# A change to a kernel

A Trainium2 kernel in Tile. Each change is traced through the code before it is run; then its result is given, and at the end why.

## The inputs

From the reference program:

~~~python
D_MODEL = 1024
BATCH = 1
SEQ = 2048
DEPTH = 1
CTX_LEN = 256
GRID_W = 64
N_DIR = 2
EPS = 1e-6
GLA_HEADS = 4
GLA_VAL = D_MODEL // 2
GLA_KEY = GLA_VAL // 2
GLA_DV = GLA_VAL // GLA_HEADS
GLA_DK = GLA_KEY // GLA_HEADS
GLA_RANK = 16
GLA_TAU = 16.0
GLA_CHUNK = 64
LRU_WIDTH = D_MODEL // 4
LRU_BLOCKS = 4
LRU_BLOCK = LRU_WIDTH // LRU_BLOCKS
LRU_CONV = 4
LRU_C = 8.0
S5_WIDTH = D_MODEL // 4
S5_GROUP = 16
S5_GROUPS = S5_WIDTH // S5_GROUP
S5_STATE = 64
MIX_WIDTH = GLA_VAL + LRU_WIDTH + S5_WIDTH
D_FF = 4 * D_MODEL
IN_COLS = 2 * GLA_KEY + 2 * GLA_VAL + N_DIR * GLA_RANK + 2 * LRU_WIDTH + S5_WIDTH
kernel_name = "hybrid_gla_rglru_s5_prefix_dit"
~~~

The reference program's inputs, by name, type and shape:

~~~text
x: float32 [1, 2048, 1024]
c: float32 [1, 1024]
ctx: float32 [1, 256, 1024]
c_ctx: float32 [1024]
w_mod: float32 [1, 1024, 6144]
b_mod: float32 [1, 6144]
norm1: float32 [1, 1024]
norm2: float32 [1, 1024]
w_in: float32 [1, 1024, 2336]
gla_up_w: float32 [1, 2, 16, 256]
gla_up_b: float32 [1, 2, 256]
gla_norm: float32 [1, 512]
lru_conv_w: float32 [1, 2, 4, 256]
lru_conv_b: float32 [1, 2, 256]
lru_wa: float32 [1, 2, 4, 64, 64]
lru_ba: float32 [1, 2, 256]
lru_wx: float32 [1, 2, 4, 64, 64]
lru_bx: float32 [1, 2, 256]
lru_lambda: float32 [1, 2, 256]
s5_lam_re: float32 [1, 2, 16, 64]
s5_lam_im: float32 [1, 2, 16, 64]
s5_log_dt: float32 [1, 2, 16]
s5_b_re: float32 [1, 2, 16, 64, 16]
s5_b_im: float32 [1, 2, 16, 64, 16]
s5_c_re: float32 [1, 2, 16, 16, 64]
s5_c_im: float32 [1, 2, 16, 16, 64]
s5_d: float32 [1, 256]
s5_glu_w: float32 [1, 256, 256]
s5_glu_b: float32 [1, 256]
w_out: float32 [1, 1024, 1024]
w_ff1: float32 [1, 1024, 4096]
w_ff2: float32 [1, 4096, 1024]
final_norm: float32 [1024]
~~~

## The kernel

This version passes the check below. Parts that the changes do not touch are left out, as marked.

~~~python
import math
from contextlib import ExitStack
import concourse.bass as bass
import concourse.tile as tile
from concourse import mybir
from concourse._compat import with_exitstack
F32 = mybir.dt.float32
F32R = mybir.dt.float32r
I32 = mybir.dt.int32
AF = mybir.ActivationFunctionType
OP = mybir.AluOpType
PSUM = bass.MemoryType.PSUM
DRAM = bass.MemoryType.DRAM
P = 128
D = 1024
KT = 8
SEQ = 2048
CTX = 256
EPS = 1e-6
HEADS = 4
NS = 16
T8 = 8
T16 = 16
NCH = SEQ // T16
CCH = CTX // T16
NP = T16 + 2
XSZ = 1312
PKW = 1408
NCOL = NCH + 2 * CCH
FFT = 32
XS, YS, ZS, WT, EV = 6, 4, 8, 11, 3
WA, WB, HB, LB = (2, 2, 3), (3, 5, 5), 3, 3
HP = 1500
WP = 1500
EP, AHEAD = 100, 1
NP2, RB, MB, XB, OW, MF, LI, GR = 300, 2, 1, 1, 2, 5000, 3, 4
RX, RY, RZ, RM, RO, RO3, XR = 3.0, 0.8, 4.0, 8.0, 1.1, 0.7, 0.3
SEG = 512
READY = (4, 5)
KEPT = ()
PV = {}
_n = 0
for _name, _w in (("bmod", 48), ("norm1", 8), ("norm2", 8), ("fnorm", 8), ("gnorm", 4),
                  ("convw", 16), ("convb", 4), ("ba", 4), ("bx", 4), ("lam", 4), ("s5d", 2), ("glub", 2),
                  ("sgn", 1)):
    PV[_name] = _n
    _n += _w
NPV = _n
COLS = ["su0", "su1", "lx0", "lx1", "k0", "k1", "q0", "q1", "gg0", "gg1", "gg2", "gg3", "lg0", "lg1"]
WIDX = {n: i for i, n in enumerate(COLS)}
VN = 272
class Streams:
    def __init__(self, tc):
        self.tc = tc
        self.done = set()
        self.live = []
        self.tm = 0.0
    def add(self, gen, ratio=1.0):
        self.live.append([gen, ratio, self.tm, None])
# ... lines 60 to 90 left out
    def drain(self):
        while self.live:
            assert self.step(None), [x[3] for x in self.live]
def chain(*gens):
    for g in gens:
        yield from g
@with_exitstack
def hybrid_block(ctx: ExitStack, tc: tile.TileContext, xT, ctxT, cc, cct, wmodA, wmodT, pv, win, wva, wvb, upw, lrini, lruw, s5v, gluw,
                 wout, w1, w2, cst, out, dbg=None):
    nc = tc.nc
    V, A, G, T, S = nc.vector, nc.scalar, nc.gpsimd, nc.tensor, nc.sync
    st = Streams(tc)
    done = st.done
    wv = (wva, wvb)
    consts = ctx.enter_context(tc.tile_pool(name="consts", bufs=1))
    psum = ctx.enter_context(tc.tile_pool(name="psum", bufs=1, space=PSUM))
    dram = ctx.enter_context(tc.tile_pool(name="dram", bufs=1, space=DRAM))
    def acc_tile():
        return psum.tile([P, 512], F32, name="acc", tag="acc", bufs=2)
    def sa_tile():
        return psum.tile([P, 512], F32, name="sa", tag="sa", bufs=3)
    def sb_tile():
        return psum.tile([P, 512], F32, name="sb", tag="sb", bufs=2)
    def mm_tile():
        return psum.tile([P, 512], F32, name="mm", tag="mm")
    side_tile = sa_tile
    def f32(ap):
        return ap.bitcast(F32)
    sites = [0]
    def ln_exp():
        sites[0] += 1
        if sites[0] not in KEPT:
            tc.keep_in_program_order(A.preload_act_table_set("natural_log_exp_and_others"))
    def next_act(*args, **kw):
        tc.keep_in_program_order(A.activation(*args, **kw))
    pvt = consts.tile([P, NPV], F32, name="pvt")
    S.dma_start(pvt, pv)
    def col(name, i=0, n=1):
        return pvt[:, PV[name] + i:PV[name] + i + n]
    ones = consts.tile([P, P], F32, name="ones")
    V.memset(ones, 1.0)
    epst = consts.tile([P, 2], F32, name="epst")
    V.memset(epst[:, 0:1], EPS)
    V.memset(epst[:, 1:2], 1e-33)
    ident = consts.tile([P, P], F32, name="ident")
    modl = consts.tile([P, 48], F32, name="modl")
    modc = consts.tile([P, 16], F32, name="modc")
    gsc1 = consts.tile([P, 16], F32, name="gsc1")
    gsc2 = consts.tile([P, 8], F32, name="gsc2")
    segs = ["c", 0, 1, 2, 3]
    def seg_n(s):
        return CTX if s == "c" else SEG
    su_l = dram.tile([T8, 256, 4, 64], F32, name="su_l")
    su_c = dram.tile([T8, 256, CTX // T8], F32, name="su_c")
    lx_l = dram.tile([256, SEQ + 6], F32, name="lx_l")
    lx_c = dram.tile([256, CTX + 6], F32, name="lx_c")
    lrt_l = dram.tile([48, SEQ + 1], F32, name="lrt_l")
    lrt_c = dram.tile([48, CTX + 1], F32, name="lrt_c")
    k_d = {s: dram.tile([256, seg_n(s)], F32, name=f"k_{s}") for s in segs}
    v_d = {s: dram.tile([seg_n(s), 512], F32, name=f"v_{s}") for s in segs}
    q_d = {s: dram.tile([256, SEG], F32, name=f"q_{s}") for s in range(4)}
    gg_d = {s: dram.tile([512, SEG], F32, name=f"gg_{s}") for s in range(4)}
    lg_d = {s: dram.tile([256, SEG], F32, name=f"lg_{s}") for s in range(4)}
    hf_d = {s: dram.tile([256, SEG], F32, name=f"hf_{s}") for s in range(4)}
    lr_d = {s: dram.tile([256, SEG], F32, name=f"lru_{s}") for s in range(4)}
    y_d = [dram.tile([T8, P, 4, 64], F32, name=f"y_{i}") for i in range(2)]
    pk_d = dram.tile([NS, P, PKW], F32, name="pk_d")
    tb_d = dram.tile([NS, P, 2 * NCOL], F32, name="tb_d")
    NB = 18
    qq_d = dram.tile([8, P, 1024], F32, name="qq_d")
    kk_d = dram.tile([8, P, 1024], F32, name="kk_d")
    ds_d = dram.tile([NB, 64, 512], F32, name="ds_d")
    sf_d = dram.tile([16, 64, 512], F32, name="sf_d")
    bs_d = dram.tile([64, 512], F32, name="bs_d")
# ... lines 165 to 171 left out
    gl = side_cm.enter_context(tc.tile_pool(name="gl", bufs=1, side="right"))
    side = side_cm.enter_context(tc.tile_pool(name="side", bufs=1, side="right"))
    def slots(tag, size, bufs):
        def w(*shape, rows=P, dtype=F32):
            n = 1
            for d_ in shape:
                n *= d_
            t = side.tile([P, size], dtype, name=tag, tag=tag, bufs=bufs)[0:rows, 0:n]
            if len(shape) == 2:
                t = t.rearrange("p (a b) -> p a b", b=shape[1])
            elif len(shape) == 3:
                t = t.rearrange("p (a b c) -> p a b c", b=shape[1], c=shape[2])
            elif len(shape) == 4:
                t = t.rearrange("p (a b c d) -> p a b c d", b=shape[1], c=shape[2], d=shape[3])
            return t
        return w
    w = slots("w", XSZ, XS)
    wg = slots("wg", 1024, YS)
    wl = slots("wl", 515, ZS)
    mid = ctx.enter_context(tc.tile_pool(name="mid", bufs=1))
    big = ctx.enter_context(tc.tile_pool(name="big", bufs=1))
    def big_pair():
        return [big.tile([P, KT, SEG], F32R, name=n, tag=n, bufs=2) for n in ("hH", "hL")]
    ip_cm = ExitStack()
    ip = ip_cm.enter_context(tc.tile_pool(name="ip", bufs=1))
    S.dma_start(ident, cst[:, 0:P])
    ct_ = consts.tile([P, KT, 2], F32, name="ct_")
    csg = ip.tile([P, KT, 2], F32, name="csg", tag="ev", bufs=EV)
    cbl = ip.tile([P, D], F32, name="cbl")
    def silu_c():
        S.dma_start(cbl, bass.AP(tensor=cc.tensor, offset=cc.offset, ap=[[0, P], [1, D]]))
        sgm = ip.tile([P, D], F32, name="sgm", tag="wm", bufs=MB)
        A.activation(sgm, cbl, AF.Sigmoid)
        V.tensor_tensor(cbl, cbl, sgm, OP.mult)
    def mod_first():
        wm = []
        with tc.high_priority(MF):
            S.dma_start(ct_, cct)
            for i in range(4):
                t = big.tile([P, 2, 2 * D], F32, name="wm", tag=("hH", "hL")[i % 2], bufs=2)
                for j in range(2):
                    k = 2 * i + j
                    S.dma_start(t[:, j, :], wmodA[k * P:(k + 1) * P, :])
                wm.append(t)
            A.activation(csg, ct_, AF.Sigmoid)
            V.tensor_tensor(ct_, ct_, csg, OP.mult)
        ms = [sa_tile(), sa_tile(), sb_tile(), sb_tile()]
        for k in range(KT):
            for j in range(4):
                T.matmul(ms[j][0:2, :], ct_[:, k, :], wm[k // 2][:, k % 2, j * 512:(j + 1) * 512], start=k == 0, stop=k == KT - 1)
        pt = acc_tile()[:, 0:32].rearrange("p (a b) -> p a b", b=2)
        for j in range(4):
            e = ip.tile([2, 512], F32, name="me", tag="ev", bufs=EV)
            A.copy(e, ms[j][0:2, :])
            for i in range(4):
                T.transpose(pt[:, 4 * j + i, :], e[:, i * P:(i + 1) * P], ident[0:2, 0:2])
        V.tensor_tensor(modl[:, 0:16], pt[:, :, 0], col("bmod", 0, 16), OP.add)
        V.tensor_tensor(modc, pt[:, :, 1], col("bmod", 0, 16), OP.add)
        V.scalar_tensor_tensor(gsc1[:, 0:8], modl[:, 8:16], 1.0, col("norm1", 0, 8), OP.add, OP.mult)
        V.scalar_tensor_tensor(gsc1[:, 8:16], modc[:, 8:16], 1.0, col("norm1", 0, 8), OP.add, OP.mult)
    def mod_rest(pool, j0, j1, tag="wm", bufs=MB):
        for j in range(j0, j1):
            wm = pool.tile([P, D], F32, name="wm", tag=tag, bufs=bufs)
            S.dma_start(wm, wmodT[(j - 16) * P:(j - 15) * P, :])
            V.scalar_tensor_tensor(wm, wm, 1.0, cbl, OP.mult, OP.mult, accum_out=modl[:, j:j + 1])
            V.tensor_tensor(modl[:, j:j + 1], modl[:, j:j + 1], col("bmod", j), OP.add)
            yield 1.2
        done.add("mod")
    def hprep(pool, src, t0, n, hH, hL, gsc, sh):
        x = pool.tile([P, KT, n], F32, name="x", tag="x", bufs=XB)
        S.dma_start(x, src[:, t0:t0 + n].rearrange("(k p) t -> p k t", p=P))
        a, sq = (pool.tile([P, KT // 2, n], F32, name=q, tag=q) for q in ("ssum", "sq"))
        for k, q in ((0, a), (4, sq)):
            A.activation(q, x[:, k:k + 4, :], AF.Square)
        V.tensor_tensor(a, a, sq, OP.add)
        for k in (2, 1):
            V.tensor_tensor(a[:, 0:k, :], a[:, 0:k, :], a[:, k:2 * k, :], OP.add)
        ps = mm_tile()[:, :n]
        T.matmul(ps, ones, a[:, 0, :], start=True, stop=True)
        r = a[:, 1, :]
        A.activation(r, ps, AF.Ln, scale=1.0 / D, bias=epst[:, 0:1])
        A.activation(r, r, AF.Exp, scale=-0.5)
        low = set()
        for k in range(KT):
            V.scalar_tensor_tensor(x[:, k, :], x[:, k, :], gsc[:, k:k + 1], r, OP.mult, OP.mult)
            A.activation(hH[:, k, :], x[:, k, :], AF.Identity, bias=sh[:, k:k + 1])
            for q in range(KT if k == KT - 1 else k - LI + 1):
                if q not in low:
                    low.add(q)
                    V.scalar_tensor_tensor(hL[:, q, :], x[:, q, :], sh[:, q:q + 1], f32(hH[:, q, :]), OP.add, OP.subtract)
    def wsplit(pool, src, shape, tag, bufs, parts=None):
        n = 1
        for d_ in shape:
            n *= d_
        raw = pool.tile([P, n], F32, name=tag + "R", tag=tag + "R", bufs=bufs[0])
        H, L = parts or [pool.tile([P] + shape, F32R, name=tag + q, tag=tag + q, bufs=b) for q, b in zip("HL", bufs[1:])]
        Hf, Lf = (t if len(shape) == 1 else t.rearrange("p a b -> p (a b)") for t in (H, L))
        S.dma_start(raw, src)
        A.copy(Hf, raw)
        V.tensor_tensor(Lf, raw, f32(Hf), OP.subtract)
        return H, L
    def mm3(acc, wH, wL, hH, hL, first, last):
        T.matmul(acc, wH, hH, start=first, stop=False)
        T.matmul(acc, wH, hL, start=False, stop=False)
        T.matmul(acc, wL, hH, start=False, stop=last)
    def evac(acc, n):
        e = ip.tile([P, SEG], F32, name="ev", tag="ev", bufs=EV)[:, :n]
        A.copy(e, acc)
        return e
    def put(name, s, acc):
# ... lines 282 to 284 left out
        if kind == "su":
            if s == "c":
                e = ip.tile([P, SEG], F32, name="evc", tag="ev", bufs=EV)[:, :n]
                e = e.rearrange("p (s c) -> p s c", s=T8)
                A.copy(e, acc[:, :n].rearrange("p (c s) -> p s c", s=T8))
                G.dma_start(su_c[:, rows, :].rearrange("s c t -> c s t"), e)
            else:
# ... lines 292 to 295 left out
        if kind == "lx":
            dst = lx_c if s == "c" else lx_l
            t0 = 3 if s == "c" else 3 + s * SEG
            G.dma_start(dst[rows, t0:t0 + n], e)
            return
        dst = {"k": k_d, "q": q_d, "gg": gg_d, "lg": lg_d}[kind]
        G.dma_start(dst[s][rows, :], e)
    hh = {}
    def h_of(s):
        n = seg_n(s)
        hH, hL = (t[:, :, :n] for t in big_pair())
        hh[s] = (hH, hL)
        src, t0 = (ctxT, 0) if s == "c" else (xT, s * SEG)
        gsc, sh = (gsc1[:, 8:16], modc[:, 0:8]) if s == "c" else (gsc1[:, 0:8], modl[:, 0:8])
        with tc.high_priority(HP):
            for t in range(0, n, 256):
                hprep(ip, src, t0 + t, 256, hH[:, :, t:t + 256], hL[:, :, t:t + 256], gsc, sh)
    def v_cols(c, chunks):
        with tc.high_priority(WP):
            ws = [wsplit(ip, wv[c][:, j * 4 * VN:(j + 1) * 4 * VN], [4, VN], "w", WA) for j in range(2)]
        for s in chunks:
            hH, hL = hh[s]
            nb = seg_n(s) // P
            pt = mm_tile()[:16, :nb * P]
            for b in range(nb):
                acc = acc_tile()[:, :VN]
                sl = slice(b * P, (b + 1) * P)
                for k in range(KT):
                    wH, wL = ws[k // 4]
                    mm3(acc, hH[:, k, sl], hL[:, k, sl], wH[:, k % 4, :], wL[:, k % 4, :], k == 0, k == KT - 1)
                with tc.high_priority(WP):
                    ev = evac(acc, VN)
                    S.dma_start(v_d[s][sl, c * 256:(c + 1) * 256], ev[:, 0:256])
                if b:
                    T.transpose(*last, ident)
                last = pt[:, sl], ev[:, 256:272]
                yield 2.8
            T.transpose(*last, ident)
            le = ip.tile([P, SEG], F32, name="ev", tag="ev", bufs=EV)[:16, :nb * P]
            A.copy(le, pt)
            dst, t0 = (lrt_c, 0) if s == "c" else (lrt_l, s * SEG)
            S.dma_start(dst[32 * c:32 * c + 16, t0 + c:t0 + c + nb * P], le)
            done.add(f"v{c}_{s}")
    def in_proj(plan):
        for names, chunks in plan:
# ... lines 341 to 344 left out
            for name in names.split():
# ... lines 346 to 350 left out
                for s in chunks:
                    hH, hL = hh[s]
                    acc = acc_tile()[:, :seg_n(s)]
                    for k in range(KT):
                        mm3(acc, wH[:, k, :], wL[:, k, :], hH[:, k, :], hL[:, k, :], k == 0, k == KT - 1)
                        if k % GR == GR - 1 and k < KT - 1:
                            yield (5.2 if s != "c" else 2.6) * GR / KT
                    with tc.high_priority(WP):
                        put(name, s, acc)
                    done.add(f"{name}_{s}")
                    yield (5.2 if s != "c" else 2.6) * GR / KT
    lwt = mid.tile([P, 8, P], F32, name="lwt")
    nsp = consts.tile([P, 4], F32, name="nsp")
    hend = consts.tile([P, 4], F32, name="hend")
    def lru_init():
        S.dma_start(lwt, lruw)
        z, e, u = w(4), w(4), w(4)
        lam = col("lam", 0, 4)
        A.activation(z, lam, AF.Abs)
        A.activation(e, z, AF.Exp, scale=-1.0)
        V.tensor_scalar(u, e, 1.0, None, OP.add)
        A.activation(z, u, AF.Ln)
        V.scalar_tensor_tensor(u, u, -1.0, e, OP.add, OP.subtract)
        V.tensor_tensor(z, z, u, OP.subtract)
        V.tensor_scalar(e, lam, -1.0, 0.0, OP.mult, OP.max)
        V.tensor_tensor(z, z, e, OP.add)
        V.tensor_scalar(nsp, z, -4.0, None, OP.mult)
        V.tensor_scalar(hb, col("ba", 0, 8), 0.5, None, OP.mult)
    hb = consts.tile([P, 8], F32, name="hb")
    def lru(d, order, wl=wl):
        for s in order:
            n = seg_n(s)
# ... lines 383 to 388 left out
            for ss in need:
                for ct in range(2):
                    yield f"lx{ct}_{ss}"
            src, t0 = (lx_c, 0) if s == "c" else (lx_l, s * SEG)
            t0 += 3 * d
            cts = range(2)
            ms = [d * 2 + ct for ct in cts]
            xw, y, r, i = ([wl(n + 3) for ct in cts] for _ in range(4))
            def tap(ct, k):
                o = k if d == 0 else 3 - k
                return xw[ct][:, o:o + n], col("convw", ms[ct] * 4 + k)
            for ct in cts:
                S.dma_start(xw[ct], src[ct * P:(ct + 1) * P, t0:t0 + n + 3])
            y, r, i = ([t[:, :n] for t in q] for q in (y, r, i))
            th = y
# ... lines 404 to 446 left out
    rho = gl.tile([P, 16], F32, name="rho")
    def s5_params():
        sv, keep1, keep2, keep3, tmp = w(48 + 512), w(1312), w(1232), w(4 * NP * 16 - 64), w(1184)
        def part(t, o, *shape):
            n = 1
            for d_ in shape:
                n *= d_
            t = t[:, o:o + n]
            return t.rearrange("p (a b) -> p a b", b=shape[1]) if len(shape) == 2 else t.rearrange(
                "p (a b c) -> p a b c", b=shape[1], c=shape[2])
# ... lines 457 to 463 left out
        B = [t[:, i:i + 256].rearrange("p (g h) -> p g h", h=16) for t, i in ((sv, 48), (sv, 304), (cmat, 0), (cmat, 256))]
        cnt = [0, 0]
        def t16():
            cnt[0] += 1
            return tmps[:, cnt[0] - 1, :]
        MAGIC = 12582912.0
# ... lines 470 to 552 left out
            def top(a):
                return a[:, m:m + 1, :].to_broadcast([P, n, 16])
# ... lines 555 to 558 left out
        for _ in range(3):
# ... lines 560 to 582 left out
        def bc(a):
            return a.unsqueeze(2).to_broadcast([P, 16, 16])
# ... lines 585 to 600 left out
    NG = 2
    def s5_prep(b):
        g0 = b * NG
        gs = slice(g0, g0 + NG)
        cmul = s5["cmul"]
        (ser, sei), (sfr, sfi) = s5["se"], s5["sf"]
        (br, bi), (bur, bui), (cr, ci) = s5["b"], s5["bu"], s5["c"]
        ee, tt = w(2 * NG, NP, 16), w(2 * NG, NP, 16)
        er, en, t1, t2 = ee[:, 0:NG], ee[:, NG:], tt[:, 0:NG], tt[:, NG:]
        def cb_(a, n):
            return a[:, gs, :].unsqueeze(2).to_broadcast([P, NG, n, 16])
        def sb_(a, n):
            return a.rearrange("p j g -> p g j")[:, gs, :].unsqueeze(3).to_broadcast([P, NG, n, 16])
        cmul(er, en, cb_(cr, NP), cb_(ci, NP), sb_(ser, NP), sb_(sei, NP), (t1, t2), neg_i=True)
        yield 4
        ff_ = w(2 * NG, T16, 16)
        fr, fi = ff_[:, 0:NG], ff_[:, NG:]
        cmul(fr, fi, cb_(bur, T16), cb_(bui, T16), sb_(sfr, T16), sb_(sfi, T16), (t1[:, :, 0:T16, :], t2[:, :, 0:T16, :]))
        bm = w(2 * NG, 2, P)
        for j, f in enumerate((fr, fi)):
            pt = side_tile().rearrange("p (a m) -> p a m", a=4)
            for g in range(NG):
                for i in range(2):
                    T.transpose(pt[:, g * 2 + i, :], f[:, g, i * 8:(i + 1) * 8, :].rearrange("p a b -> p (a b)"), ident)
            for g in range(NG):
                A.copy(bm[:, 2 * g + j], pt[:, 2 * g:2 * g + 2, :])
        yield 4
        W = T16 * 16
        kp = [side_tile()[:16, :NG * W].rearrange("p (g m) -> p g m", g=NG) for _ in range(2)]
        for g in range(NG):
            for d, (rows, sl) in enumerate(((slice(0, 64), slice(0, T16)), (slice(64, 128), slice(2, NP)))):
                o = kp[d][:, g, :]
                T.matmul(o, br[rows, g0 + g, :], er[rows, g, sl, :].rearrange("p a b -> p (a b)"), start=True, stop=False)
                T.matmul(o, bi[rows, g0 + g, :], en[rows, g, sl, :].rearrange("p a b -> p (a b)"), start=False, stop=True)
        rs = w(NG, 2 * W - 16, rows=16)
        A.copy(rs[:, :, 0:W], kp[1])
        A.copy(rs[:, :, W:2 * W - 16], kp[0][:, :, 16:W])
        V.tensor_tensor(rs[:, :, W - 16:W], rs[:, :, W - 16:W], kp[0][:, :, 0:16], OP.add)
        for s in range(T8):
            S.dma_start(pk_d[gs, s * 16:(s + 1) * 16, 1024:1408].rearrange("g h m -> h g m"),
                        rs[:, :, (7 - s) * 16:(7 - s) * 16 + 384])
        S.dma_start(pk_d[gs, :, 512:1024].rearrange("g p m -> p g m"), bm.rearrange("p (g j) i m -> p g (j i m)", g=NG))
        for j, e in enumerate((er, en)):
            S.dma_start(pk_d[gs, :, j * W:(j + 1) * W].rearrange("g p m -> p g m"),
                        e[:, :, 1:1 + T16, :].rearrange("p g a b -> p g (a b)"))
        yield 2
# ... lines 647 to 657 left out
            def stp(a):
                return a[:, k, gs].unsqueeze(2).to_broadcast([P, n, wd])
# ... lines 660 to 692 left out
        def both(a):
            return a.unsqueeze(1).to_broadcast([P, 2, a.shape[1]])
# ... lines 695 to 718 left out
        py = side_tile()[:, :2 * NCH]
# ... lines 720 to 733 left out
    upt = gl.tile([48, 512], F32, name="upt")
    sc16 = gl.tile([P, 2], F32, name="sc16")
    c0s = mid.tile([P, 4, NB + 2], F32, name="c0s")
    x2s = mid.tile([P, 4, NB], F32, name="x2s")
    a1s = mid.tile([P, 4, NB], F32, name="a1s")
    rmask = gl.tile([P, SEG], F32, name="rmask")
    def gla_init():
        S.dma_start(upt, upw)
        S.dma_start(rmask, cst[:, 128 + 512 + 512:128 + 512 * 3])
        V.tensor_scalar(sc16[:, 0:1], col("sgn"), -1.0 / 16, None, OP.mult)
        V.tensor_scalar(sc16[:, 1:2], col("sgn"), 1.0 / 16, None, OP.mult)
    def h4(t):
        return t.rearrange("p (h t) -> p h t", h=4)
    fst = {}
    def gla_prep(s, blocks, other=False):
# ... lines 749 to 754 left out
        def flat(t):
            return t.rearrange("p (h t) -> p h t", h=4)
        def runs(t):
            return t.rearrange("p (g t) -> p g t", t=P)
        def hb_(t):
            return t.rearrange("p (h b t) -> p h b t", h=4, b=2)
        for b in blocks:
            bl = slice(b * P, (b + 2) * P)
            lt = side.tile([P, 256], F32, name="glt", tag="glt", bufs=2)[0:48]
            S.dma_start(lt, (lrt_c if s == "c" else lrt_l)[:, (0 if s == "c" else s * SEG) + b * P:][:, 0:256])
            if other:
                x = ip.tile([P, 2048], F32, name="x", tag="x", bufs=XB)
                own = [x[:, 0:1024], x[:, 1024:2048]] + [ip.tile([P, 1024], F32, name=q, tag=q) for q in ("ssum", "sq")]
            else:
                own = [wg(1024) for _ in range(3 if s == "c" else 4)]
            blk = b if s == "c" else 2 + 4 * s + b
            two = slice(blk, blk + 2)
            kd, s1, s2 = own[0:3]
            ksrc = k_d[s][:, bl].rearrange("(h d) t -> d h t", d=64)
            S.dma_start(flat(kd[0:64]), ksrc)
# ... lines 775 to 780 left out
            for j in range(2):
                pl = sb_tile()
                for i in range(2):
                    h = 2 * j + i
                    T.matmul(pl[:, i * 256:(i + 1) * 256], upt[:, h * P:(h + 1) * P], lt, start=True, stop=True)
                half = slice(j * 512, (j + 1) * 512)
                A.activation(s2[:, half], pl, AF.Relu, scale=-1.0)
                A.activation(s1[:, half], pl, AF.Abs)
            A.activation(s1, s1, AF.Exp, scale=-1.0)
            A.activation(s1, s1, AF.Ln, bias=1.0)
            V.tensor_tensor(s1, s1, s2, OP.add)
            for j in range(2):
                half = slice(j * 512, (j + 1) * 512)
                V.tensor_tensor_scan(s2[:, half], rmask, s1[:, half], 0.0, OP.mult, OP.add)
            yield 3
            G.tensor_copy(c0s[:, :, two], hb_(s2)[:, :, :, 0])
            G.tensor_copy(x2s[0:64, :, two], hb_(s2)[0:64, :, :, 63])
            V.tensor_tensor(runs(s1), runs(s2), runs(s2)[:, :, 63:64].to_broadcast([P, 8, P]), OP.subtract)
            G.tensor_copy(x2s[64:128, :, two], hb_(s1)[64:128, :, :, 127])
            A.activation(s2, s1, AF.Exp, scale=sc16[:, 0:1])
            A.activation(s1, s1, AF.Exp, scale=sc16[:, 1:2])
            G.tensor_copy(a1s[0:64, :, two], hb_(s2)[0:64, :, :, 127])
            G.tensor_copy(a1s[64:128, :, two], hb_(s2)[64:128, :, :, 0])
            V.tensor_tensor(kd, kd, s1, OP.mult)
            if s != "c":
                V.scalar_tensor_tensor(qd, qd, 0.125, s2, OP.mult, OP.mult)
                S.dma_start(qq_d[(blk - 2) // 2], qd)
                S.dma_start(kk_d[(blk - 2) // 2], kd)
            bd = side.tile([64, 4, 2], F32, name="bd", tag="bd", bufs=2)
            A.activation(bd, x2s[0:64, :, two], AF.Exp, scale=-1.0 / 16)
            V.tensor_tensor(bd, bd, a1s[0:64, :, two], OP.mult)
            yield 4
            S.dma_start(s1.rearrange("p (b e) -> p b e", b=2), v_d[s][bl, :].rearrange("(b p) e -> p b e", p=P))
            halves = [slice(i * 512, (i + 1) * 512) for i in range(2)]
            for i, half in enumerate(halves):
                pk = sb_tile()
                for h in range(HEADS):
# ... lines 818 to 831 left out
            for i in range(2):
# ... lines 833 to 835 left out
                elif blk + i < NB - 1:
                    new = side.tile([P, 512], F32, name="fs", tag="fs", bufs=2)[0:64]
# ... lines 838 to 844 left out
    def gla_ends():
        le = wg(2, rows=48)
        S.dma_start(le[:, 0:1], lrt_c[:, CTX:CTX + 1])
        S.dma_start(le[:, 1:2], lrt_l[:, SEQ:SEQ + 1])
        tm, tn = wg(8), wg(8)
        pl = sb_tile()[:, 0:8]
        for h in range(HEADS):
            T.matmul(pl[:, 2 * h:2 * h + 2], upt[:, h * P:(h + 1) * P], le, start=True, stop=True)
        A.activation(tm, pl, AF.Relu, scale=-1.0)
        A.activation(tn, pl, AF.Abs)
        A.activation(tn, tn, AF.Exp, scale=-1.0)
        A.activation(tn, tn, AF.Ln, bias=1.0)
        V.tensor_tensor(tn, tn, tm, OP.add)
        V.tensor_copy(c0s[:, :, NB:NB + 2], tn.rearrange("p (h t) -> p h t", h=4))
        yield 2
    a2 = mid.tile([P, 4, NB], F32, name="a2")
    bdec = mid.tile([P, 4, NB], F32, name="bdec")
    nxt = mid.tile([P, 4, NB], F32, name="nxt")
    onesI = mid.tile([P, P], F32, name="onesI")
    mup = mid.tile([P, P], F32, name="mup")
    S.dma_start(onesI, cst[:, 128:256])
    S.dma_start(mup, cst[:, 640:768])
    def heads(t):
        return t.unsqueeze(1).to_broadcast([P, HEADS, P])
    ffp = {}
    def wide(n):
        return ffp["p"].tile([P, SEG + 3], F32, name="t", tag="t", bufs=WT)[:, 0:n]
    def ws(s, n, tag="t"):
        if s < 3 or "p" in ffp:
            bufs, size = {"t": (WT, SEG + 3), "ss": (2, SEG), "ow": (OW, SEG)}[tag]
            return [ffp["p"].tile([P, size], F32, name=tag, tag=tag, bufs=bufs)[:, 0:SEG] for _ in range(n)]
        if tag == "ss":
            return [side.tile([P, SEG], F32, name="fs", tag="fs", bufs=2) for _ in range(n)]
        o = []
        for i in range(0, n, 2):
            t = wg(1024)
            o += [t[:, 0:512], t[:, 512:1024]][:n - i]
        return o
    def decays():
        V.tensor_copy(nxt[64:128, :, 0:1], c0s[64:128, :, 1:2])
        V.tensor_copy(nxt[64:128, :, 1:2], c0s[64:128, :, NB:NB + 1])
        V.tensor_copy(nxt[64:128, :, 2:NB - 1], c0s[64:128, :, 3:NB])
        V.tensor_copy(nxt[64:128, :, NB - 1:NB], c0s[64:128, :, NB + 1:NB + 2])
        V.tensor_tensor(x2s[64:128], x2s[64:128], nxt[64:128], OP.add)
        A.activation(a2, x2s, AF.Exp, scale=-1.0 / 16)
        V.tensor_tensor(bdec, a1s, a2, OP.mult)
    def put_cat(cH, cL, src):
        A.copy(cH, src)
        V.tensor_tensor(cL, src, f32(cH), OP.subtract)
    bst = {}
    def back_step(ss, blk):
        rows = slice(64, 128)
        def step(dst, src, at):
            S.dma_start(dst[rows], ds_d[at])
            for h in range(HEADS):
                hc = slice(h * P, (h + 1) * P)
                V.scalar_tensor_tensor(dst[rows, hc], src[rows, hc], bdec[rows, h, at:at + 1], dst[rows, hc], OP.mult, OP.add)
        if blk == 15:
            first = side.tile([P, SEG], F32, name="first", tag="first")
# ... lines 904 to 910 left out
    def open_ff():
        S.dma_start(bs_d, bst["s"][64:128])
        st.drain()
        ip_cm.close()
        side_cm.close()
        ffp["p"] = side_cm.enter_context(tc.tile_pool(name="ff", bufs=1, side="right", reuse_waits="tile"))
        bst["s"], = ws(3, 1, "ss")
        S.dma_start(bst["s"][64:128], bs_d)
    def read_out(s):
# ... lines 920 to 996 left out
        for ct in range(2):
# ... lines 998 to 1000 left out
            S.dma_start(u_.rearrange("p (t w) -> p t w", w=64), su_l[:, rows, s, :].rearrange("t c w -> c t w"))
            V.scalar_tensor_tensor(y_, u_, col("s5d", ct), y_, OP.mult, OP.add)
            A.activation(y_, y_, AF.Gelu_apprx_tanh)
            sg.append(y_)
# ... lines 1005 to 1008 left out
        for ct in range(2):
            ps = sb_tile()
            for k in range(2):
                T.matmul(ps, gw[:, k, ct * P:(ct + 1) * P], sg[k], start=k == 0, stop=k == 1)
            z = zs[ct]
            A.activation(z, ps, AF.Sigmoid, bias=col("glub", ct))
            V.tensor_tensor(z, z, sg[ct], OP.mult)
            put_cat(cH[:, 6 + ct, :], cL[:, 6 + ct, :], z)
        yield 5
    def out_proj(s):
        early = []
        if s == 3:
            yield "cat6_3"
            cH, cL = act[s]
            room = [t.rearrange("p k (i m) -> p (k i) m", m=P) for t in big_pair()]
            big_pair()
            def place(i):
                return room[i // 4][:, i % 4 * KT:(i % 4 + 1) * KT, :]
            for m in range(4):
                parts = None
                if m == 2:
                    parts = [ip.tile([P, KT, P], F32R, name=q, tag=q) for q in ("ssum", "sq")]
                if m == 3:
                    parts = [place(0), place(1)]
                wH, wL = wsplit(ip, wout[m], [KT, P], "w", WA, parts)
                acc = (acc_tile, acc_tile, mm_tile, sa_tile)[m]()
                for k in range(6):
                    mm3(acc, wH[:, k, :], wL[:, k, :], cH[:, k, :], cL[:, k, :], k == 0, False)
                early.append((wH, wL, acc))
                yield 4
            ready = {m: wsplit(ip, wout[m], [KT, P], "w", WA, [place(2 * m - 6), place(2 * m - 5)]) for m in READY}
            open_ff()
            V.scalar_tensor_tensor(gsc2, modl[:, 32:40], 1.0, col("norm2", 0, 8), OP.add, OP.mult)
            yield 0.1
        cH, cL = act[s]
        xa = ffp["p"].tile([P, KT, SEG], F32, name="xa", tag="xa", bufs=2)
        xas[s] = xa
        ssq = ffp["p"].tile([P, SEG], F32, name="ssq", tag="ssq")
        def proj(m, ws_, acc, ts_, prio=0):
# ... lines 1048 to 1053 left out
            with tc.high_priority(prio):
# ... lines 1055 to 1057 left out
                else:
                    sq = (ffp["p"].tile([P, SEG], F32, name="sr", tag="sr", bufs=RB) if s == 3 else ws(s, 1, "ow")[0])[:, ts_]
                    A.activation(sq, xr, AF.Square)
                    V.tensor_tensor(ssq[:, ts_], ssq[:, ts_], sq, OP.add)
        def norm(ts_, lag):
            ps = (mm_tile() if s == 3 else sb_tile())[:, ts_]
            T.matmul(ps, ones, ssq[:, ts_], start=True, stop=True)
            r = ssq[:, ts_]
            if ts_.start == 0:
                ln_exp()
            next_act(r, ps, AF.Ln, scale=1.0 / D, bias=epst[:, 0:1])
            next_act(r, r, AF.Exp, scale=-0.5)
            xs = []
            def xs_(k):
                return home[:, k, ts_] if s == 3 else xs[k]
            low = []
            for k in range(KT):
                if s < 3:
                    x, = ws(s, 1, "ow")
                    xs.append(x)
                V.scalar_tensor_tensor(xs_(k), xa[:, k, ts_], gsc2[:, k:k + 1], r, OP.mult, OP.mult)
                A.activation(cH[:, k, ts_], xs_(k), AF.Identity, bias=modl[:, 24 + k:25 + k])
                for q in range(KT if k == KT - 1 else k - lag + 1)[len(low):]:
                    low.append(q)
                    V.scalar_tensor_tensor(cL[:, q, ts_], xs_(q), modl[:, 24 + q:25 + q], f32(cH[:, q, ts_]), OP.add, OP.subtract)
        def weights(m):
            if m < len(early):
                return early[m][0:2]
            return ready[m] if s == 3 and m in ready else wsplit(ffp["p"], wout[m], [KT, P], "w", WB)
        home = ffp["p"].tile([P, KT, SEG], F32, name="xs", tag="xa", bufs=2) if s == 3 else None
        if s == 3:
            ffp["p"].tile([P, KT, SEG], F32, name="xs", tag="xa", bufs=2)
        full, cuts = slice(0, SEG), [slice(0, 256), slice(256, SEG)]
        whole = 6 if s == 3 else 8
        for m in range(whole):
            proj(m, weights(m), early[m][2] if m < len(early) else acc_tile() if s == 3 else sb_tile(), full)
            yield 6
        if whole == 8:
            norm(full, 0)
        else:
            lastw = [(weights(m), acc_tile()) for m in range(whole, 8)]
            for ts_ in cuts:
                for m, (ws_, acc) in zip(range(whole, 8), lastw):
                    proj(m, ws_, acc, ts_, 2 * NP2 if ts_.start else 0)
            for ts_ in cuts:
                with tc.high_priority(NP2):
                    norm(ts_, KT)
        yield 8
        done.add(f"h2_{s}")
    def ff_seg(s):
        hH, hL = act[s]
        ff, xa = ffp["p"], xas[s]
        hid = {}
        wts = {}
        def split(f, second):
            if second:
                wts["2", f] = wsplit(ff, w2[f], [D], "w", WB)
            else:
                wts["1", f] = wsplit(ff, w1[f], [KT, P], "w", WB)
        def ff1_mm(f, acc, ts_):
            wH, wL = wts["1", f]
            for k in range(KT):
                T.matmul(acc[:, ts_], wH[:, k, :], hH[:, k, ts_], start=k == 0, stop=False)
                T.matmul(acc[:, ts_], wL[:, k, :], hH[:, k, ts_], start=False, stop=False)
            for k in range(KT):
                T.matmul(acc[:, ts_], wH[:, k, :], hL[:, k, ts_], start=False, stop=k == KT - 1)
        first = {}
        def ff1(f):
# ... lines 1126 to 1139 left out
            sH = ff.tile([P, SEG], F32R, name="sH", tag="sH", bufs=HB)
            sL = ff.tile([P, SEG], F32R, name="sL", tag="sL", bufs=LB)
            r = ff.tile([P, SEG], F32, name="sr", tag="sr", bufs=RB)
# ... lines 1143 to 1146 left out
            hid[f] = (sH, sL)
        def final_norm(ssq, ts_, n, step=4):
            t0 = s * SEG + ts_.start
            for k in range(KT):
                V.scalar_tensor_tensor(xa[:, k, ts_], xa[:, k, ts_], col("fnorm", k), ssq, OP.mult, OP.mult)
                if k % step == step - 1:
                    ks = slice(k + 1 - step, k + 1)
                    S.dma_start(out[ks.start * P:ks.stop * P, t0:t0 + n].rearrange("(k p) t -> p k t", p=P), xa[:, ks, ts_])
        def ff2(g, cuts=((0, SEG),)):
            w2t = [wts.pop(("2", 2 * g + i)) for i in range(2)]
            fs = ff.tile([P, SEG], F32, name="fs", tag="fs") if g == ng - 1 else None
            for a0, a1 in cuts:
                ssq = fs[:, a0:a1] if g == ng - 1 else None
                for m in range(8):
                    acc = sa_tile()[:, :a1 - a0]
                    mc = slice(m * P, (m + 1) * P)
                    for i in range(2):
                        wH, wL = w2t[i]
                        sH, sL = hid[2 * g + i]
                        mm3(acc, wH[:, mc], wL[:, mc], sH[:, a0:a1], sL[:, a0:a1], i == 0, i == 1)
                    with tc.high_priority(EP):
                        V.scalar_tensor_tensor(xa[:, m, a0:a1], acc, modl[:, 40 + m:41 + m], xa[:, m, a0:a1], OP.mult, OP.add)
                    if ssq is not None:
                        sq = ff.tile([P, SEG], F32, name="sr", tag="sr", bufs=RB)[:, :a1 - a0] if m else ssq
                        A.activation(sq, xa[:, m, a0:a1], AF.Square)
                        if m:
                            V.tensor_tensor(ssq, ssq, sq, OP.add)
                if ssq is not None:
                    ps = mm_tile()[:, :a1 - a0]
                    T.matmul(ps, ones, ssq, start=True, stop=True)
                    A.activation(ssq, ps, AF.Ln, scale=1.0 / D, bias=epst[:, 0:1])
                    A.activation(ssq, ssq, AF.Exp, scale=-0.5)
                    if a1 < SEG:
                        A.activation(consts.tile([P, 1], F32, name="fl"), epst[:, 0:1], AF.Ln)
            if g == ng - 1:
                for a0, a1 in cuts:
                    final_norm(fs[:, a0:a1], slice(a0, a1), a1 - a0, 2 if a1 == SEG and s == 0 else 4)
        ng = FFT // 2
        last = ((0, 256), (256, 512)) if s == 0 else ((0, SEG),)
# ... lines 1186 to 1190 left out
        splits = []
        for i, (f, a) in enumerate(steps):
            splits += [(i, a, False)] if f == ff1 else [(i, 2 * a, True), (i, 2 * a + 1, True)]
        for i, (f, a) in enumerate(steps):
            while splits and splits[0][0] <= i + AHEAD:
                split(*splits.pop(0)[1:])
# ... lines 1197 to 1199 left out
            else:
                ff2(a, last if a == ng - 1 else ((0, SEG),))
                yield 10
    with tc.high_priority(MF + 1000):
        for _ in s5_params():
            pass
    mod_first()
    gla_init()
    lru_init()
    def xstream():
        for b in range(NS // NG):
            yield from s5_prep(b)
            if b % 2:
                yield from s5_tables(2 * b - 2)
        for g in range(NS):
            yield from s5_run(g)
        done.add("s5")
    def ystream():
        yield from gla_prep("c", (0,))
        for x in (0, 1):
            yield from gla_prep(x, (0, 2))
        for x in (2, 3):
            yield from gla_prep(x, (0,))
    def ystream2():
        for x in (2, 3):
            yield from gla_prep(x, (2,), True)
        yield from gla_ends()
        done.add("gla")
    silu_c()
    st.add(xstream(), RX)
    st.add(ystream(), RY)
    st.add(ystream2(), RY)
    st.add(chain(lru(1, ["c"]), lru(0, ["c", 0, 1]), lru(1, [3]), lru(0, [2, 3])), RZ)
    st.add(mod_rest(ip, 16, 48), RM)
    st.add(chain(read_out(3)), RO3)
    A4, G4, B6 = "su0 su1 lx0 lx1", "gg0 gg1 gg2 gg3 lg0 lg1", "v0 v1 k0 k1 q0 q1"
    st.run(chain(in_proj([("h", "c"), ("h", 0), (A4 + " v0 v1 k0 k1", ["c"]), ("h", 1), (A4, [0]), (A4, [1]),
                          (B6, [0, 1]), (G4, [0]), ("h", 3), (G4, [1]), ("h", 2), (A4, [3]), (B6, [3, 2]), (A4, [2]),
                          (G4, [3]), (G4, [2])]),
                 out_proj(3)))
    for s in (3, 2, 1, 0):
        if s:
            st.add(chain(lru(1, [s - 1], wide), read_out(s - 1), out_proj(s - 1)), RO)
        st.run(ff_seg(s))
        st.drain()
    side_cm.close()
def pack(i):
# ... lines 1247 to 1250 left out
    def cols(v, n):
        return np.asarray(v).reshape(n, P).T
    r = {}
    r["xT"] = c_(a["x"][0].T)
    r["ctxT"] = c_(a["ctx"][0].T)
    r["cc"] = c_(np.concatenate([a["c"], a["c_ctx"][None]], 0))
    r["cct"] = c_(r["cc"].reshape(2, KT, P).transpose(2, 1, 0).reshape(P, 16))
# ... lines 1258 to 1262 left out
    def lruv(n):
        return a[n][0].reshape(2, 2, P).transpose(2, 0, 1).reshape(P, 4)
# ... lines 1265 to 1271 left out
    def ktile(m):
        return m.reshape(KT, P, -1).transpose(1, 0, 2).reshape(P, -1)
    tiles = []
# ... lines 1275 to 1297 left out
    def dp(n):
        return a[n][0].transpose(0, 2, 1).reshape(P, NS)
# ... lines 1300 to 1313 left out
    r["cst"] = c_(np.concatenate([eye, np.tile(two, (1, 4)), np.tile(low, (1, 4)), rm], 1))
    return {n: v.astype(f4, copy=False) for n, v in r.items()}
_INS = ["xT", "ctxT", "cc", "cct", "wmodA", "wmodT", "pv", "win", "wva", "wvb", "upw", "lrini", "lruw", "s5v", "gluw", "wout", "w1", "w2", "cst"]
def kernel(**inputs):
# ... lines 1318 to 1323 left out
    for name in _INS:
        arrays[f"in_{name}_dram"] = packed[name]
        args.append(nc.dram_tensor(f"in_{name}_dram", packed[name].shape, F32, kind="ExternalInput").ap())
    args.append(nc.dram_tensor("out_0_dram", (D, SEQ), F32, kind="ExternalOutput").ap())
# ... lines 1328 to 1332 left out
~~~

## The check

Each version is built for the chip and then run in the instruction-level simulator with its race detector on. The run must end, and the outputs must be finite and agree with the reference within bounds. A version can fail by a data race, a semaphore race, a deadlock, NaN or inf, wrong values, a read of memory that it has not written, or a refusal by the build. The simulator fills memory that was never written with NaN and refuses most reads of bytes that still belong to an earlier tile. Tile gives a tile its slot at its first write; tiles of one tag take their slots in the order in which the code first writes them, while other ready work may be reordered; a deadlock over slots is found when the kernel is built. The race detector takes semaphore waits and drains, with what follows from them, as order. Queue order serves between TensorE's matmuls and transposes, except in the row-tile case below; on another engine it does not order a compute instruction's write after an earlier compute instruction's read, whatever the distance. It also counts as data races, when nothing orders them, two engines on one PSUM bank and 32-partition quadrant, reads included; two matmuls from different row tiles of one tiling mode into one bank and quadrant; and two Pool instructions in which different Q7 cores both read or both write the same 16 partitions, the cores being counted from each operand's start partition. A wait on an engine's compute instruction covers its earlier compute instructions. Most reads of SBUF or PSUM bytes last written under another tensor's name are refused, padding included.

## Change 1, to the kernel above

~~~diff
--- before.py
+++ after.py
@@ -36,6 +36,7 @@
 NP2, RB, MB, XB, OW, MF, LI, GR = 300, 2, 1, 1, 2, 5000, 3, 4
 RX, RY, RZ, RM, RO, RO3, XR = 3.0, 0.8, 4.0, 8.0, 1.1, 0.7, 0.3
 SEG = 512
+CX = 1
 READY = (4, 5)
 KEPT = ()
 PV = {}
@@ -129,7 +130,7 @@
         return pvt[:, PV[name] + i:PV[name] + i + n]
     ones = consts.tile([P, P], F32, name="ones")
     V.memset(ones, 1.0)
-    epst = consts.tile([P, 2], F32, name="epst")
+    epst = consts.tile([P, 16], F32, name="epst")
     V.memset(epst[:, 0:1], EPS)
     V.memset(epst[:, 1:2], 1e-33)
     ident = consts.tile([P, P], F32, name="ident")
@@ -197,38 +198,47 @@
     S.dma_start(ident, cst[:, 0:P])
     ct_ = consts.tile([P, KT, 2], F32, name="ct_")
     csg = ip.tile([P, KT, 2], F32, name="csg", tag="ev", bufs=EV)
+    c32 = wl(KT, 16, 2)
     cbl = ip.tile([P, D], F32, name="cbl")
     def silu_c():
         S.dma_start(cbl, bass.AP(tensor=cc.tensor, offset=cc.offset, ap=[[0, P], [1, D]]))
         sgm = ip.tile([P, D], F32, name="sgm", tag="wm", bufs=MB)
         A.activation(sgm, cbl, AF.Sigmoid)
         V.tensor_tensor(cbl, cbl, sgm, OP.mult)
+    ctx_x = []
     def mod_first():
         wm = []
         with tc.high_priority(MF):
             S.dma_start(ct_, cct)
             for i in range(4):
+                if i == CX:
+                    x = [wg(4, 256) for _ in range(2)]
+                    ctx_x.extend((x, hstat(ip, x, ctxT, 0, CTX, [wg(4, 256) for _ in range(2)])))
                 t = big.tile([P, 2, 2 * D], F32, name="wm", tag=("hH", "hL")[i % 2], bufs=2)
                 for j in range(2):
                     k = 2 * i + j
                     S.dma_start(t[:, j, :], wmodA[k * P:(k + 1) * P, :])
                 wm.append(t)
             A.activation(csg, ct_, AF.Sigmoid)
-            V.tensor_tensor(ct_, ct_, csg, OP.mult)
-        ms = [sa_tile(), sa_tile(), sb_tile(), sb_tile()]
-        for k in range(KT):
-            for j in range(4):
-                T.matmul(ms[j][0:2, :], ct_[:, k, :], wm[k // 2][:, k % 2, j * 512:(j + 1) * 512], start=k == 0, stop=k == KT - 1)
-        pt = acc_tile()[:, 0:32].rearrange("p (a b) -> p a b", b=2)
-        for j in range(4):
-            e = ip.tile([2, 512], F32, name="me", tag="ev", bufs=EV)
-            A.copy(e, ms[j][0:2, :])
+            V.tensor_tensor(c32, ct_.unsqueeze(2).to_broadcast([P, KT, 16, 2]), csg.unsqueeze(2).to_broadcast([P, KT, 16, 2]), OP.mult)
+        with tc.high_priority(MF + 2000):
+            ms = sb_tile()
+            for k in range(KT):
+                for j in range(4):
+                    T.matmul(ms[32 * j:32 * (j + 1), :], c32[:, k].rearrange("p a b -> p (a b)"), wm[k // 2][:, k % 2, j * 512:(j + 1) * 512],
+                             start=k == 0, stop=k == KT - 1, tile_position=(0, 32 * j))
+            pt = acc_tile()
+            e = ip.tile([P, 512], F32, name="me", tag="ev", bufs=EV)
+            A.copy(e, ms)
             for i in range(4):
-                T.transpose(pt[:, 4 * j + i, :], e[:, i * P:(i + 1) * P], ident[0:2, 0:2])
-        V.tensor_tensor(modl[:, 0:16], pt[:, :, 0], col("bmod", 0, 16), OP.add)
-        V.tensor_tensor(modc, pt[:, :, 1], col("bmod", 0, 16), OP.add)
-        V.scalar_tensor_tensor(gsc1[:, 0:8], modl[:, 8:16], 1.0, col("norm1", 0, 8), OP.add, OP.mult)
-        V.scalar_tensor_tensor(gsc1[:, 8:16], modc[:, 8:16], 1.0, col("norm1", 0, 8), OP.add, OP.mult)
+                T.transpose(pt[:, i * P:(i + 1) * P], e[:, i * P:(i + 1) * P], ident)
+            pt = pt.rearrange("p (i j r) -> p j i r", i=4, j=4)
+            def four(t):
+                return t.rearrange("p (j i) -> p j i", j=4)
+            V.tensor_tensor(four(modl[:, 0:16]), pt[:, :, :, 0], four(col("bmod", 0, 16)), OP.add)
+            V.tensor_tensor(four(modc), pt[:, :, :, 1], four(col("bmod", 0, 16)), OP.add)
+            V.scalar_tensor_tensor(gsc1[:, 0:8], modl[:, 8:16], 1.0, col("norm1", 0, 8), OP.add, OP.mult)
+            V.scalar_tensor_tensor(gsc1[:, 8:16], modc[:, 8:16], 1.0, col("norm1", 0, 8), OP.add, OP.mult)
     def mod_rest(pool, j0, j1, tag="wm", bufs=MB):
         for j in range(j0, j1):
             wm = pool.tile([P, D], F32, name="wm", tag=tag, bufs=bufs)
@@ -237,28 +247,32 @@
             V.tensor_tensor(modl[:, j:j + 1], modl[:, j:j + 1], col("bmod", j), OP.add)
             yield 1.2
         done.add("mod")
-    def hprep(pool, src, t0, n, hH, hL, gsc, sh):
-        x = pool.tile([P, KT, n], F32, name="x", tag="x", bufs=XB)
-        S.dma_start(x, src[:, t0:t0 + n].rearrange("(k p) t -> p k t", p=P))
-        a, sq = (pool.tile([P, KT // 2, n], F32, name=q, tag=q) for q in ("ssum", "sq"))
-        for k, q in ((0, a), (4, sq)):
-            A.activation(q, x[:, k:k + 4, :], AF.Square)
+    def hstat(pool, x, src, t0, n, stat):
+        for i in range(2):
+            S.dma_start(x[i], src[i * 512:(i + 1) * 512, t0:t0 + n].rearrange("(k p) t -> p k t", p=P))
+        a, sq = stat
+        for i, q in enumerate((a, sq)):
+            A.activation(q, x[i], AF.Square)
+        ln_exp()
         V.tensor_tensor(a, a, sq, OP.add)
         for k in (2, 1):
             V.tensor_tensor(a[:, 0:k, :], a[:, 0:k, :], a[:, k:2 * k, :], OP.add)
         ps = mm_tile()[:, :n]
         T.matmul(ps, ones, a[:, 0, :], start=True, stop=True)
         r = a[:, 1, :]
-        A.activation(r, ps, AF.Ln, scale=1.0 / D, bias=epst[:, 0:1])
-        A.activation(r, r, AF.Exp, scale=-0.5)
+        next_act(r, ps, AF.Ln, scale=1.0 / D, bias=epst[:, 0:1])
+        next_act(r, r, AF.Exp, scale=-0.5)
+        return r
+    def hprep(x, r, hH, hL, gsc, sh):
         low = set()
         for k in range(KT):
-            V.scalar_tensor_tensor(x[:, k, :], x[:, k, :], gsc[:, k:k + 1], r, OP.mult, OP.mult)
-            A.activation(hH[:, k, :], x[:, k, :], AF.Identity, bias=sh[:, k:k + 1])
+            xk = x[k // 4][:, k % 4, :]
+            V.scalar_tensor_tensor(xk, xk, gsc[:, k:k + 1], r, OP.mult, OP.mult)
+            A.activation(hH[:, k, :], xk, AF.Identity, bias=sh[:, k:k + 1])
             for q in range(KT if k == KT - 1 else k - LI + 1):
                 if q not in low:
                     low.add(q)
-                    V.scalar_tensor_tensor(hL[:, q, :], x[:, q, :], sh[:, q:q + 1], f32(hH[:, q, :]), OP.add, OP.subtract)
+                    V.scalar_tensor_tensor(hL[:, q, :], x[q // 4][:, q % 4, :], sh[:, q:q + 1], f32(hH[:, q, :]), OP.add, OP.subtract)
     def wsplit(pool, src, shape, tag, bufs, parts=None):
         n = 1
         for d_ in shape:
@@ -305,11 +319,16 @@
         n = seg_n(s)
         hH, hL = (t[:, :, :n] for t in big_pair())
         hh[s] = (hH, hL)
-        src, t0 = (ctxT, 0) if s == "c" else (xT, s * SEG)
         gsc, sh = (gsc1[:, 8:16], modc[:, 0:8]) if s == "c" else (gsc1[:, 0:8], modl[:, 0:8])
-        with tc.high_priority(HP):
+        with tc.high_priority(MF + 2000 if s == "c" else HP):
             for t in range(0, n, 256):
-                hprep(ip, src, t0 + t, 256, hH[:, :, t:t + 256], hL[:, :, t:t + 256], gsc, sh)
+                if s == "c":
+                    x, r = ctx_x
+                else:
+                    x = ip.tile([P, KT, 256], F32, name="x", tag="x", bufs=XB)
+                    x = [x[:, 0:4, :], x[:, 4:8, :]]
+                    r = hstat(ip, x, xT, s * SEG + t, 256, [ip.tile([P, 4, 256], F32, name=q, tag=q) for q in ("ssum", "sq")])
+                hprep(x, r, hH[:, :, t:t + 256], hL[:, :, t:t + 256], gsc, sh)
     def v_cols(c, chunks):
         with tc.high_priority(WP):
             ws = [wsplit(ip, wv[c][:, j * 4 * VN:(j + 1) * 4 * VN], [4, VN], "w", WA) for j in range(2)]
@@ -376,6 +395,7 @@
         V.tensor_tensor(z, z, e, OP.add)
         V.tensor_scalar(nsp, z, -4.0, None, OP.mult)
         V.tensor_scalar(hb, col("ba", 0, 8), 0.5, None, OP.mult)
+        yield 0.5
     hb = consts.tile([P, 8], F32, name="hb")
     def lru(d, order, wl=wl):
         for s in order:
@@ -786,8 +806,9 @@
                 half = slice(j * 512, (j + 1) * 512)
                 A.activation(s2[:, half], pl, AF.Relu, scale=-1.0)
                 A.activation(s1[:, half], pl, AF.Abs)
-            A.activation(s1, s1, AF.Exp, scale=-1.0)
-            A.activation(s1, s1, AF.Ln, bias=1.0)
+            ln_exp()
+            next_act(s1, s1, AF.Exp, scale=-1.0)
+            next_act(s1, s1, AF.Ln, bias=1.0)
             V.tensor_tensor(s1, s1, s2, OP.add)
             for j in range(2):
                 half = slice(j * 512, (j + 1) * 512)
@@ -852,8 +873,9 @@
             T.matmul(pl[:, 2 * h:2 * h + 2], upt[:, h * P:(h + 1) * P], le, start=True, stop=True)
         A.activation(tm, pl, AF.Relu, scale=-1.0)
         A.activation(tn, pl, AF.Abs)
-        A.activation(tn, tn, AF.Exp, scale=-1.0)
-        A.activation(tn, tn, AF.Ln, bias=1.0)
+        ln_exp()
+        next_act(tn, tn, AF.Exp, scale=-1.0)
+        next_act(tn, tn, AF.Ln, bias=1.0)
         V.tensor_tensor(tn, tn, tm, OP.add)
         V.tensor_copy(c0s[:, :, NB:NB + 2], tn.rearrange("p (h t) -> p h t", h=4))
         yield 2
@@ -1021,7 +1043,6 @@
             yield "cat6_3"
             cH, cL = act[s]
             room = [t.rearrange("p k (i m) -> p (k i) m", m=P) for t in big_pair()]
-            big_pair()
             def place(i):
                 return room[i // 4][:, i % 4 * KT:(i % 4 + 1) * KT, :]
             for m in range(4):
@@ -1085,8 +1106,6 @@
                 return early[m][0:2]
             return ready[m] if s == 3 and m in ready else wsplit(ffp["p"], wout[m], [KT, P], "w", WB)
         home = ffp["p"].tile([P, KT, SEG], F32, name="xs", tag="xa", bufs=2) if s == 3 else None
-        if s == 3:
-            ffp["p"].tile([P, KT, SEG], F32, name="xs", tag="xa", bufs=2)
         full, cuts = slice(0, SEG), [slice(0, 256), slice(256, SEG)]
         whole = 6 if s == 3 else 8
         for m in range(whole):
@@ -1174,10 +1193,10 @@
                 if ssq is not None:
                     ps = mm_tile()[:, :a1 - a0]
                     T.matmul(ps, ones, ssq, start=True, stop=True)
-                    A.activation(ssq, ps, AF.Ln, scale=1.0 / D, bias=epst[:, 0:1])
-                    A.activation(ssq, ssq, AF.Exp, scale=-0.5)
-                    if a1 < SEG:
-                        A.activation(consts.tile([P, 1], F32, name="fl"), epst[:, 0:1], AF.Ln)
+                    if a0 == 0:
+                        ln_exp()
+                    next_act(ssq, ps, AF.Ln, scale=1.0 / D, bias=epst[:, 0:1])
+                    next_act(ssq, ssq, AF.Exp, scale=-0.5)
             if g == ng - 1:
                 for a0, a1 in cuts:
                     final_norm(fs[:, a0:a1], slice(a0, a1), a1 - a0, 2 if a1 == SEG and s == 0 else 4)
@@ -1205,7 +1224,6 @@
             pass
     mod_first()
     gla_init()
-    lru_init()
     def xstream():
         for b in range(NS // NG):
             yield from s5_prep(b)
@@ -1229,7 +1247,7 @@
     st.add(xstream(), RX)
     st.add(ystream(), RY)
     st.add(ystream2(), RY)
-    st.add(chain(lru(1, ["c"]), lru(0, ["c", 0, 1]), lru(1, [3]), lru(0, [2, 3])), RZ)
+    st.add(chain(lru_init(), lru(1, ["c"]), lru(0, ["c", 0, 1]), lru(1, [3]), lru(0, [2, 3])), RZ)
     st.add(mod_rest(ip, 16, 48), RM)
     st.add(chain(read_out(3)), RO3)
     A4, G4, B6 = "su0 su1 lx0 lx1", "gg0 gg1 gg2 gg3 lg0 lg1", "v0 v1 k0 k1 q0 q1"
~~~

### Trace

1. The diff in order.
 - `CX = 1` is new.
 - `epst` grows from 2 to 16 columns.
 - `c32 = wl(KT, 16, 2)` is a new tile of tag "wl".
 - `mod_first` calls `hstat` at `i == CX` with four `wg(4, 256)` tiles. It writes `c32`, uses one `sb_tile` with four column tiles, one `acc_tile`, and full 128x128 transposes.
 - `hprep` is split into `hstat` and `hprep`, with `next_act` for Ln and Exp.
 - `h_of` takes `ctx_x` for "c".
 - `lru_init` gains `yield 0.5` and becomes a generator, run at the head of the lru chain. Its `w(4)` tiles are of tag "w".
 - `gla_prep`, `gla_ends` and `ff2` get `ln_exp()` and `next_act`. The tile "fl" goes.
 - The unwritten second `big_pair()` and the unwritten second "xs" tile go.

2. `epst`: are columns 2 to 15 read? The printed readers take `epst[:, 0:1]`, written by `V.memset(epst[:, 0:1], EPS)`. The growth is 56 bytes, and "fl" leaves. Closed.

3. `c32` holds 8*16*2 = 256 of 515 columns, all written by one `V.tensor_tensor`. For k=0, k=4 and k=7, `c32[:, k]` flattens to 32 columns, column 2a+b carrying condition b. It is first written before any lru "wl" tile and its readers are all in `mod_first`. Its operands have three free dimensions in SBUF and the output is in SBUF. Closed.

4. The matmuls: for j = 0, 1, 2, 3 the output starts at partition 0, 32, 64, 96 and `tile_position=(0, 32 * j)` matches it, with K=128 in row tile 0. Could `start` of one group clear another's bits? The Trainium skill (PSUM) says the zero region is the bank times the quadrants written, so four quadrants are four independent groups. No two row tiles are involved. The 512 fp32 columns fill exactly one bank. Closed.

5. The transposes: `A.copy(e, ms)` reads 128 rows, all written. For i=0 and i=3 the output column is i*128+32j+r and holds value e[32j+r, i*128+p], the modulation row j*512+i*128+p, so index 4j+i. The view `"p (i j r) -> p j i r"` with r = 0 or 1, beside `four(...)` as (j i), picks the same index. `modc` takes r=1. The values agree.

6. `hstat` for the context: x[0], x[1], a and sq take 4 of YS = 4 "wg" slots. All four chunks of `a` are written by Square before the adds, and `r = a[:, 1, :]` is overwritten only after its sum was used. `x[k // 4][:, k % 4, :]` gives x[0][0] at k=0, x[1][0] at k=4 and x[1][3] at k=7, as before. Does a later "wg" tile block? `gla_prep("c")` reads `k_d["c"]`, a product of the c projections, which follow `h_of("c")`, the last reader of these slots. Its opening waits are partly left out, but the data direction is right. Closed on the printed part.

7. The kept order of Ln and Exp: can an early kept instruction need a later one? `hstat` of segment 1 at t=256 needs the "x" slot, freed by `hprep` at t=0. That needs the "hH" slot of "c", freed by the c projections, traced earlier. In `gla_prep` the kept pair comes before `yield 3`, and what follows is unkept. No cycle is seen.

8. The removed second `big_pair()` and second "xs" tile were never written. A slot is taken at the first write, so their removal changes no slot. Closed.

9. `lru_init`: it was traced between `gla_init()` and the streams, when no `s5_prep` was open. Now it is traced when the chain first steps. Its lines are `z, e, u = w(4), w(4), w(4)`, and tag "w" has XS = 6 slots. Who else holds "w" then? `s5_params` makes `sv, keep1, keep2, keep3, tmp`. `s5_prep` reads `s5["se"]`, `s5["sf"]`, `s5["b"]`, `s5["bu"]` and `s5["c"]` for every b up to 7. Sizes: se 2*18*16 = 576, sf 512, b 512, bu 512, c 512, in all 2624 columns. That alone is two slots of 1312, and the step tables `a[:, k, gs]` come on top. Three keep tiles held to the last prep fit this. The lines that bind them are left out.

10. How many slots does one `s5_prep` need? `ee` and `tt` are written by the first `cmul`, then `yield 4`. Then `ff_` is written while `tt` serves as scratch and `ee` is live, which makes three. `bm` follows on the slot of `tt`, and `rs` on that of `ff_`. With three kept, 3 + 3 = 6 = XS, exactly full. More than three kept would already stop the passing code.

11. Now the interleaving. `st.add(xstream(), RX)` is first in the list, and every stream starts at the same `tm`. `step` and `run` are partly left out, so the pick is not certain, but xstream is runnable at once and can reach its first yield before the chain at RZ steps. Then tag "w" is first written in the order tt, ee, z, e, u, ff_, bm, rs.
 - ee and tt take two of three free slots, and z takes the third.
 - e needs a slot. z is not free, since `A.activation(e, z, AF.Exp, scale=-1.0)` reads it.
 - tt is not free: its views t1 and t2 are used by the second `cmul`, which writes ff_, and ff_ comes after e and u in the tag order.
 - ee is read until the `pk_d` DMAs, after rs, which is later still.
 So e waits for tt, tt waits for the write of ff_, and ff_ waits for e and u.

12. Could another point of entry escape? At the second `yield 4`, ee and bm are live and z takes the last slot. e waits for bm, whose DMA is traced after the yield. The bytes of `rs` also come after e and u, and ee stays live until its DMAs, traced after that write of rs. `A.activation(z, u, AF.Ln)` keeps z occupied. bm's own DMA needs no new "w" tile, so bm can be freed for e. u then still needs ee or another slot: ee is stored by DMAs that need no rs data, so this entry can drain. Correction: only the entry at the first yield closes the cycle, since there the ff_ write itself is the blocked access. Entry before xstream, or after `yield 2`, is harmless.

13. `ff2`: `if a0 == 0: ln_exp()` only loads tables, and the values do not depend on it. `norm` of s-1 and the final Ln of s both follow their data in trace order. Nothing is found.

14. Weighing: arithmetic, PSUM quadrants and new operands hold. The one fault is the slot cycle in tag "w" once `lru_init` is traced inside an open `s5_prep`. It rests on three kept tiles, which the size count supports, and on the unseen stepping taking the first added stream first. If met, it stops at build. The forecast is a deadlock over "w" slots, with a pass as the alternative if the chain steps outside that window.

Verdict before the run: it deadlocks (chance of passing: 36 in 100).

### Result

The version deadlocked.

~~~text
DeadlockException: Deadlock detected!
Tile w_525 (needed by I-528, InstActivation from kernel.py::389) is waiting for a slot of tag 'w' (without tag= or offset=, a tile's tag is its name) of pool 'side' (bufs=6); all of that tag's slots are held by w_169, w_170, w_171, w_515, w_516, w_524.
Tile wl_1460 (needed by I-1468, InstDMACopy from kernel.py::421) is waiting for a slot of tag 'wl' (without tag= or offset=, a tile's tag is its name) of pool 'side' (bufs=8); all of that tag's slots are held by wl_761, wl_762, wl_763, wl_764, wl_765, wl_766, wl_767, wl_768.
Tile glt_3003 (needed by I-3004, InstDMACopy from kernel.py::784) is waiting for a slot of tag 'glt' (without tag= or offset=, a tile's tag is its name) of pool 'side' (bufs=2); all of that tag's slots are held by glt_2626, glt_2807.
Tile x_5187 (needed by I-5190, InstDMACopy from kernel.py::794) is waiting for a slot of tag 'x' (without tag= or offset=, a tile's tag is its name) of pool 'ip' (bufs=1); all of that tag's slots are held by x_4898.
Tile sq_5189 (needed by I-5192, InstDMACopy from kernel.py::799) is waiting for a slot of tag 'sq' (without tag= or offset=, a tile's tag is its name) of pool 'ip' (bufs=1); all of that tag's slots are held by sq_4900.
Tile wR_6833 (needed by I-6834, InstDMACopy from kernel.py::283) is waiting for a slot of tag 'wR' (without tag= or offset=, a tile's tag is its name) of pool 'ip' (bufs=2); all of that tag's slots are held by wR_6760, wR_6793.
If the tiles on a line above must be live at the same time, raise bufs= for their tag or give some of them another tag.
  line 1346, in kernel: with tile.TileContext(nc) as tc:
~~~

## Trying a fix

Step 11 found it: `w_524`, `w_525` are `z`, `e`; `w_515`, `w_516` are `ee`, `tt`; `w_169` to `w_171` are kept, likely from `s5_params`, filling `bufs=6`. The scratch needs space outside "w"; the widened `epst` has twelve spare columns.

~~~diff
--- before.py
+++ after.py
@@ -384,5 +384,5 @@
     def lru_init():
         S.dma_start(lwt, lruw)
-        z, e, u = w(4), w(4), w(4)
+        z, e, u = epst[:, 4:8], epst[:, 8:12], epst[:, 12:16]
         lam = col("lam", 0, 4)
         A.activation(z, lam, AF.Abs)
~~~

`lru_init` takes no slot any more, so `ff_` can follow `ee` and `tt` as before. Columns 4 to 15 of `epst` lie clear of the constants in columns 0 and 1, each is written before it is read, and `consts` does not grow further. The waits for "wl", "glt", "x", "sq" and "wR" look like consequences, but one could be a second cycle through the kept Ln and Exp order or left-out lines. That is the main risk. Chance of passing: 85 in 100.

The patched version passed the check.

The run confirms that the slot cycle is gone and that the other waits were its consequences; the patched version was not run on a chip. The patch cures the fault, adds no order and gives up only spare columns of `epst`. "`epst` has twelve spare columns" is false: the printed lines leave fourteen, 2 to 15, of which the patch uses twelve. The kept tiles' origin in `s5_params` is a guess at left-out lines.

## Why change 1 failed

The deciding rule is stated with the check: tiles of one tag are first written in code order, so a later tile of the tag cannot overtake a waiting one to free the slot it waits for. Before the change, `lru_init()` ran after `gla_init()`, before the streams. No `s5_prep` was open, so its three scratch tiles stood beside the kept ones only.

On a chip. The build stops while the instructions are being ordered, so no program exists and nothing reaches a chip.

The trace in hindsight. Step 11 decided it: it names `e` as the blocked tile, with `ee`, `tt` and `z` among the holders.

Two guesses resting on left-out lines are borne out by the message's list: three kept tiles (steps 9 and 10), and xstream reaching its first yield before the chain.

Step 12 claims too much in "only the entry at the first yield closes the cycle". The yields of `s5_tables` and `s5_run` are not all printed, so entry there is not excluded, and entries at later points were not run. The recount of 2624 columns and of 3 + 3 = 6 slots holds. Step 7's finding of no kept-order cycle is consistent with the patched version, which keeps those lines and passes. No second fault showed.

To carry over. When a setup routine is moved into an interleaved stream, count its simultaneously live tiles of each shared tag against the slots left at every yield of the other users. Then check whether a held slot is freed only by work whose own tile of that tag comes later in code order.
